# A change to a kernel

A Trainium2 kernel in Tile for eight cores. Each change is traced through the code before it is run; then its result is given, and at the end why.

## The inputs

From the reference program:

~~~python
D_MODEL = 1024
BATCH = 1
SEQ = 256
DEPTH = 2
HEAD_DIM = 64
ROT_DIM = HEAD_DIM // 4
ROPE_THETA = 500000.0
QBLOCK = 128
EPS = 1e-6
MLA_HEADS = 8
MLA_Q_RANK = 256
MLA_KV_RANK = 128
MLA_NOPE = 64
MLA_ROPE = 32
MLA_V = 64
DIL_GROUPS = ((128, 1), (512, 4), (2048, 16))
DIL_HEADS = 4
DSA_HEADS = 8
IDX_HEADS = 8
IDX_DIM = 64
TOPK_MAX = 256
IN_SIZES = (MLA_Q_RANK, MLA_KV_RANK, MLA_ROPE,
            3 * DIL_HEADS * HEAD_DIM, 3 * DIL_HEADS * HEAD_DIM, 3 * DIL_HEADS * HEAD_DIM,
            DSA_HEADS * HEAD_DIM, HEAD_DIM, HEAD_DIM, IDX_HEADS * IDX_DIM, IDX_DIM, IDX_HEADS)
C_IN = sum(IN_SIZES)
N_BRANCH = 3
N_GROUPS = 4
EXPERTS_PER_GROUP = 8
N_EXPERTS = N_GROUPS * EXPERTS_PER_GROUP
TOP_K_SUB = 2
D_EXPERT = 256
kernel_name = "hybrid_mla_dilated_dsa_hmoe_deepnorm"
F32 = jnp.float32
_drawn_inputs = setup_float32
def setup_float32(seed: int = 0) -> dict:
    key = jax.random.key(0)
    ks = jax.random.split(key, 24)
    L, D = DEPTH, D_MODEL
    beta = (8 * DEPTH) ** -0.25
    def nrm(k, shape, scale):
        return jax.random.normal(k, shape, F32) * scale
    return {
        "x": nrm(ks[0], (BATCH, SEQ, D), 1.0),
        "w_in": nrm(ks[1], (L, D, C_IN), D ** -0.5),
        "q_norm_g": 1.0 + nrm(ks[2], (L, MLA_Q_RANK), 0.01),
        "w_uq": nrm(ks[3], (L, MLA_Q_RANK, MLA_HEADS * (MLA_NOPE + MLA_ROPE)), MLA_Q_RANK ** -0.5),
        "kv_norm_g": 1.0 + nrm(ks[4], (L, MLA_KV_RANK), 0.01),
        "w_ukv": nrm(ks[5], (L, MLA_KV_RANK, MLA_HEADS * (MLA_NOPE + MLA_V)), MLA_KV_RANK ** -0.5),
        "w_gate": nrm(ks[6], (L, D, N_BRANCH * D), D ** -0.5),
        "b_gate": nrm(ks[7], (L, N_BRANCH * D), 0.01),
        "w_a": nrm(ks[8], (L, MLA_HEADS * MLA_V, D), beta * (MLA_HEADS * MLA_V) ** -0.5),
        "w_b": nrm(ks[9], (L, DIL_HEADS * HEAD_DIM, D), beta * (DIL_HEADS * HEAD_DIM) ** -0.5),
        "w_c": nrm(ks[10], (L, DSA_HEADS * HEAD_DIM, D), beta * (DSA_HEADS * HEAD_DIM) ** -0.5),
        "w_o": nrm(ks[11], (L, D, D), beta * D ** -0.5),
        "ln1_g": 1.0 + nrm(ks[12], (L, D), 0.01),
        "ln1_b": nrm(ks[13], (L, D), 0.01),
        "w_group": nrm(ks[14], (L, D, N_GROUPS), D ** -0.5),
        "b_group": nrm(ks[15], (L, N_GROUPS), 0.01),
        "w_sub": nrm(ks[16], (L, D, N_EXPERTS), D ** -0.5),
        "b_sub": nrm(ks[17], (L, N_EXPERTS), 0.01),
        "w1": nrm(ks[18], (L, N_EXPERTS, D, D_EXPERT), D ** -0.5),
        "w3": nrm(ks[19], (L, N_EXPERTS, D, D_EXPERT), D ** -0.5),
        "w2": nrm(ks[20], (L, N_EXPERTS, D_EXPERT, D), beta * D_EXPERT ** -0.5),
        "ln2_g": 1.0 + nrm(ks[21], (L, D), 0.01),
        "ln2_b": nrm(ks[22], (L, D), 0.01),
    }
def setup_float32(seed=0):
    import zlib
    import numpy as np
    out = dict(_drawn_inputs(seed))
    spreads = {}
    factors = {'q_norm_g': 8.0,
     'kv_norm_g': 8.0,
     'b_gate': 8.0,
     'ln1_g': 3.029,
     'ln1_b': 2.994,
     'b_group': 7.02,
     'b_sub': 8.0,
     'ln2_g': 3.394,
     'ln2_b': 3.534}
    for name, (base, spread) in spreads.items():
        noise = np.random.default_rng([zlib.crc32(name.encode()), seed]).standard_normal(out[name].shape)
        drawn = base * np.exp(spread * noise) if base else spread * noise
        out[name] = jnp.asarray(drawn.astype(out[name].dtype))
    for name, factor in factors.items():
        out[name] = (out[name] * factor).astype(out[name].dtype)
    return out
def setup_inputs():
    return {k: jnp.asarray(v).astype(jnp.bfloat16) for k, v in setup_float32(0).items()}
~~~

## The kernel

This version passes the check below. Parts that the changes do not touch are left out, as marked.

~~~python
import numpy as np
import ml_dtypes
from concourse import mybir
import concourse.bass as bass
from concourse.expressions import smin, smax
G = [list(range(8))]
AF = mybir.ActivationFunctionType
OP = mybir.AluOpType
AX = mybir.AxisListType
BF = mybir.dt.bfloat16
F16 = mybir.dt.float16
F32 = mybir.dt.float32
ALPHA = 4.0 ** 0.25
NEG = -1.0e30
SENT = -3.0e38
EPS = 1e-6
K = 1024
ORDER = """
P P J P P L M X J M G J M G G J M k4 M k2 M k8 V V M k2 D M k2 M k4 D M k4 D M k4 M k2 B B S k8 S k4 S k2 B
"""
CORES = ("core_a", "core_b", "hbm")
def input_shard_spec():
    return {
        "w_gate": (None, None, CORES),
        "b_gate": (None, CORES),
        "w1": (None, CORES, None, None),
        "w3": (None, CORES, None, None),
        "w2": (None, CORES, None, None),
    }
def rope_tables():
    t = np.arange(256, dtype=np.float64)
    inv_p = 500000.0 ** (-np.arange(0, 16, 2, dtype=np.float64) / 16)
    inv_m = 500000.0 ** (-np.arange(0, 32, 2, dtype=np.float64) / 32)
    ap = t[:, None] * inv_p[None]
    am = t[:, None] * inv_m[None]
    return np.cos(ap), np.sin(ap), np.cos(am), np.sin(am)
def build_tables():
    cp, sp, cm, sm = rope_tables()
    rope_units = set(range(36, 45))
    for g in range(3):
        rope_units |= set(range(12 * g, 12 * g + 8))
    itab = np.zeros((128, 2, 256))
    for p in range(128):
        d = p % 64
        f = d % 8
        itab[p, 0] = cp[:, f] if d < 16 else 1.0
        if d < 16:
            itab[p, 1] = -sp[:, f] if d < 8 else sp[:, f]
    tab = np.zeros((8, 128, 2, 3, 256), np.float64)
    tab[:, :, 0] = 1.0
    for u in rope_units:
        r, i, h = u // 6, (u % 6) // 2, u % 2
        tab[r, 64 * h:64 * h + 64, :, i] = itab[0:64]
# ... lines 54 to 81 left out
    for pp in range(128):
        dd = pp % 32
        f = dd % 16
        ctab[pp, 0] = cm[:, f]
        ctab[pp, 1] = -sm[:, f] if dd < 16 else sm[:, f]
    cols["ktab"] = ctab.reshape(128, 512)
    cols["krt"] = np.concatenate([ctab[0:32, 0], ctab[0:32, 1], np.zeros((64, 256))])
# ... lines 89 to 95 left out
def kernel(tc, ins, outs):
# ... lines 97 to 109 left out
    with es:
# ... lines 111 to 114 left out
        reg = es.enter_context(tc.sbuf_pool(name="reg", bufs=1))
        tmp = es.enter_context(tc.sbuf_pool(name="tmp", bufs=1))
        psp = es.enter_context(tc.psum_pool(name="psp", bufs=5))
        psa = es.enter_context(tc.psum_pool(name="psa", bufs=1))
        psw = es.enter_context(tc.psum_pool(name="psw", bufs=1))
        def ps(name, dt=F32, n=512):
            return psp.tile([128, n], dt, name=name, tag="mm")
        def ps2(name):
            return psa.tile([128, 1024], F32, name=name, tag="acc")
        xn = reg.tile([128, 2, 1024], BF, name="xn", offset=0)
        nc.sync.dma_start(out=xn[:], in_=ins["x"][0].rearrange("(a p) d -> p a d", p=128))
        cc = cst.tile([128, const_np.shape[1]], F16, name="cc")
        nc.sync.dma_start(out=cc[:], in_=d_const[:, :])
        def C(k):
            o, n = off[k]
            return cc[:, o:o + n]
        W = [dict(), dict()]
        def touch(dst, src):
            if src is not None:
                nc.gpsimd.tensor_copy(dst, src)
        def load_proj(l, gate=None):
            win = wp2.tile([128, 8, 384], BF, name="win")
            touch(win[0:1, 0, 0:1], gate)
            src = ins["w_in"][l].rearrange("(k p) c -> p k c", p=128)
            nc.sync.dma_start(out=win[:], in_=src[:, :, bass.ds(wstart, 384)])
            W[l]["win"] = win
        def load_idx(l, gate=None):
            wx = wp2.tile([128, 8, 584], BF, name="wx")
            touch(wx[0:1, 0, 0:1], gate)
            nc.sync.dma_start(out=wx[:], in_=ins["w_in"][l].rearrange("(k p) c -> p k c", p=128)[:, :, 3360:3944])
            W[l].update(wx=wx)
        def prep_idx(l):
            wx = W[l]["wx"]
            wik = wp2.tile([128, 8, 2, 64], BF, name="wik")
            for j in range(2):
                nc.gpsimd.tensor_copy(wik[:, :, j, :], wx[:, :, 512:576])
            W[l].update(wik=wik)
        def load_gate(l, gate=None):
            wg = wp2.tile([128, 8, 384], BF, name="wg")
            touch(wg[0:1, 0, 0:1], gate)
            nc.sync.dma_start(out=wg[:], in_=ins["w_gate"][l].rearrange("(k p) c -> p k c", p=128))
            W[l].update(wg=wg)
        def load_mla(l, gate=None):
            wl = wp2.tile([128, 8, 448], BF, name="wl")
            touch(wl[0:1, 0, 0:1], gate)
            nc.sync.dma_start(out=wl[:, :, 0:416], in_=ins["w_in"][l].rearrange("(k p) c -> p k c", p=128)[:, :, 0:416])
            wuq = wp1.tile([128, 2, 768], BF, name="wuq")
            touch(wuq[0:1, 0, 0:1], gate)
            nc.sync.dma_start(out=wuq[:], in_=ins["w_uq"][l].rearrange("(k p) c -> p k c", p=128))
            wukv = wp1.tile([128, 1024], BF, name="wukv")
            touch(wukv[0:1, 0:1], gate)
            nc.sync.dma_start(out=wukv[:], in_=ins["w_ukv"][l])
            W[l].update(wl=wl, wuq=wuq, wukv=wukv)
        def prep_mla(l):
            wl, wuq, wukv = (W[l][n_] for n_ in ("wl", "wuq", "wukv"))
            nc.gpsimd.tensor_copy(wl[:, :, 416:432], wl[:, :, 400:416])
            nc.gpsimd.tensor_copy(wl[:, :, 432:448], wl[:, :, 384:400])
            wkv = wp2.tile([128, 2, 8, 64], BF, name="wkv")
            wk = wukv[:].rearrange("p (h s d) -> p h s d", h=8, s=2)
            for j in range(2):
                nc.gpsimd.tensor_copy(wkv[:, j], wk[:, :, j, :])
            psX = ps("psX", BF, 1024)
            for m in range(4):
                nc.tensor.transpose(psX[:, m * 128:(m + 1) * 128], wkv[:, 0, 2 * m:2 * m + 2].rearrange("p h d -> p (h d)"), identb[:])
            wkT = wp2.tile([128, 4, 128], BF, name="wkT")
            nc.any.tensor_copy(wkT[:].rearrange("p m d -> p (m d)"), psX[:, 0:512])
            wqn = wp2.tile([128, 2, 8, 64], BF, name="wqn")
            wqr = wp2.tile([128, 2, 2, 8, 32], BF, name="wqr")
            wq = wuq[:].rearrange("p k (h d) -> p k h d", h=8)
            nc.gpsimd.tensor_copy(wqn[:], wq[:, :, :, 0:64])
            nc.gpsimd.tensor_copy(wqr[:, 0], wq[:, :, :, 64:96])
            nc.gpsimd.tensor_copy(wqr[:, 1, :, :, 0:16], wq[:, :, :, 80:96])
            nc.gpsimd.tensor_copy(wqr[:, 1, :, :, 16:32], wq[:, :, :, 64:80])
            W[l].update(wkv=wkv, wkT=wkT, wqn=wqn, wqr=wqr)
        def load_router(l, gate=None):
            wr = wp2.tile([128, 8, 36], BF, name="wr")
            br = wp2.tile([32, 36], BF, name="br")
            touch(wr[0:1, 0, 0:1], gate)
            touch(wr[0:1, 0, 4:5], gate)
            touch(br[0:1, 0:1], gate)
            touch(br[0:1, 4:5], gate)
            nc.sync.dma_start(out=wr[:, :, 0:4], in_=ins["w_group"][l].rearrange("(k p) c -> p k c", p=128))
            nc.sync.dma_start(out=wr[:, :, 4:36], in_=ins["w_sub"][l].rearrange("(k p) c -> p k c", p=128))
            nc.sync.dma_start(out=br[:, 0:4], in_=ins["b_group"][l:l + 1].to_broadcast([32, 4]))
            nc.sync.dma_start(out=br[:, 4:36], in_=ins["b_sub"][l:l + 1].to_broadcast([32, 32]))
            W[l].update(wr=wr, br=br)
        def load_out(l, gate=None):
            wabc = wp1.tile([128, 10, 1024], BF, name="wabc")
            wo = wp1.tile([128, 8, 1024], BF, name="wo")
            for k, (a, b) in {"w_a": (0, 4), "w_b": (4, 6), "w_c": (6, 10)}.items():
                touch(wabc[0:1, a, 0:1], gate)
                nc.sync.dma_start(out=wabc[:, a:b], in_=ins[k][l].rearrange("(k p) c -> p k c", p=128))
            for h in range(2):
                touch(wo[0:1, 4 * h, 0:1], gate)
                nc.sync.dma_start(out=wo[:, 4 * h:4 * h + 4], in_=ins["w_o"][l, 512 * h:512 * h + 512].rearrange("(k p) c -> p k c", p=128))
            W[l].update(wabc=wabc, wo=wo)
        def load_moe13(l, gate=None):
            w1 = wp1.tile([128, 4, 8, 256], BF, name="w1")
            w3 = wp1.tile([128, 4, 8, 256], BF, name="w3")
            for e in range(4):
                touch(w1[0:1, e, 0, 0:1], gate)
                touch(w3[0:1, e, 0, 0:1], gate)
                nc.sync.dma_start(out=w1[:, e], in_=ins["w1"][l, e].rearrange("(k p) c -> p k c", p=128))
                nc.sync.dma_start(out=w3[:, e], in_=ins["w3"][l, e].rearrange("(k p) c -> p k c", p=128))
            W[l].update(w1=w1, w3=w3)
        def load_moe2(l, gate=None):
            w2 = wp1.tile([128, 4, 2, 1024], BF, name="w2")
            for e in range(4):
                touch(w2[0:1, e, 0, 0:1], gate)
                nc.sync.dma_start(out=w2[:, e], in_=ins["w2"][l, e].rearrange("(k p) c -> p k c", p=128))
            W[l].update(w2=w2)
        identb = cst.tile([128, 128], BF, name="identb")
        nc.vector.tensor_copy(identb[:], C("ident"))
        load_proj(0)
        wz = cst.tile([128, 512], BF, name="wz")
        nc.vector.memset(wz[:], 0.0)
        rt = cst.tile([128, 2, 3, 256], F16, name="rt")
        nc.sync.dma_start(out=rt[:], in_=d_tab[bass.ds(pid128, 128)].rearrange("p (a i t) -> p a i t", a=2, i=3))
        load_idx(0)
        load_gate(0)
        load_mla(0)
        mk = cst.tile([128, 4, 256], BF, name="mk")
        nc.sync.dma_start(out=mk[:], in_=d_mask[bass.ds(pid128, 128)].rearrange("p (a t) -> p a t", a=4))
        eye = cst.tile([128, 128], F32, name="eye")
        nc.sync.dma_start(out=eye[:], in_=d_eye[:, :])
        load_router(0)
        vb = cst.tile([128, 128], BF, name="vb")
        nc.vector.memset(vb[:], 0.0)
        nc.gpsimd.dma_start(out=vb[64:70, :], in_=ins["b_gate"][:, :].flatten().rearrange("(a p) -> a p", p=128))
        nc.gpsimd.dma_start(out=vb[70:74, :], in_=ins["q_norm_g"][:, :].flatten().rearrange("(a p) -> a p", p=128))
        nc.gpsimd.dma_start(out=vb[74:76, :], in_=ins["kv_norm_g"][:, :])
        for j, k in enumerate(("ln1_g", "ln1_b", "ln2_g", "ln2_b")):
            nc.gpsimd.dma_start(out=vb[16 * j:16 * j + 16, :], in_=ins[k][:, :].flatten().rearrange("(a p) -> a p", p=128))
        onesD = cst.tile([128, 3, 128], F32, name="onesD")
        nc.vector.memset(onesD[:, 0], 1.0 / 1024)
        nc.vector.memset(onesD[:, 1], 1.0 / 256)
        nc.vector.memset(onesD[:, 2], 1.0 / 128)
        ones32 = cst.tile([32, 128], F16, name="ones32")
        nc.vector.memset(ones32[:], 1.0)
        QBd = cst.tile([128, 3, 256], F16, name="QBd")
        QBc = cst.tile([128, 2, 128], F16, name="QBc")
        QBi = cst.tile([128, 2, 128], F16, name="QBi")
        QBq = cst.tile([128, 2, 4, 2, 32], F16, name="QBq")
        rep = cst.tile([64, 128], F32, name="rep")
        nc.vector.tensor_scalar(rep[:], C("delta")[0:64], 0.0, None, OP.is_gt)
        for t_ in (QBd, QBc, QBi, QBq):
            nc.gpsimd.memset(t_[:], 0.0)
        xg = act.tile([128, 8, 8, 32], F16, name="xg")
        for a in range(2):
            xps = ps("xps", BF, 1024)
            for t in range(8):
                nc.tensor.transpose(xps[:, t * 128:(t + 1) * 128], xn[:, a, t * 128:(t + 1) * 128], identb[:])
            for r in range(4):
                nc.vector.tensor_copy(
                    xg[:, 4 * a + r], xps[:].rearrange("p (t r c) -> p r t c", t=8, r=4)[:, r])
        x16 = act.tile([128, 8, 32], F16, name="x16")
        nc.vector.tensor_copy(x16[:].rearrange("p t c -> p (t c)"), xg[:].rearrange("p r t c -> p (r t c)")[:, bass.ds(pid * 256, 256)])
        ax = act.tile([128, 8, 32], F32, name="ax")
        nc.vector.tensor_scalar(ax[:].rearrange("p t c -> p (t c)"),
                                xg[:].rearrange("p r t c -> p r (t c)")[:, bass.ds(pid, 1), :].squeeze(1) if False else
                                xg[:].rearrange("p r t c -> p (r t c)")[:, bass.ds(pid * 256, 256)],
                                ALPHA, None, OP.mult)
        vps = ps("vps", BF, 1024)
        nc.tensor.transpose(vps[:, 0:128], vb[:], identb[:])
        pv = cst.tile([128, 128], F32, name="pv")
        nc.vector.tensor_copy(pv[:], vps[:, 0:128])
        hb = cst.tile([128, 6], F32, name="hb")
        nc.vector.tensor_scalar(hb[:], pv[:, 64:70], 0.5, None, OP.mult)
        def bcast(o, i, how, pat):
            with tc.collective(replica_groups=G, shared_outs=[o], sems=1) as c:
                inc = c.remote_dma_broadcast_einops(o, i, remote_sem=c.sems[0], **{how: pat})
                c.wait_inc(c.sems[0], inc, acquire=[o])
        def gather_x(x16):
            xg_ = act.tile([128, 8, 8, 32], F16, name="xg")
            bcast(xg_[:].rearrange("p r t c -> p r (t c)"), x16[:].rearrange("p t c -> p (t c)"),
                  "repeat", "R p f -> S p R f")
            return xg_
        I32 = mybir.dt.int32
        def rsqrt(v, n, name):
            y = tmp.tile([128, n], F32, name="rsy" + name)
            t = tmp.tile([128, n], F32, name="rst" + name)
            nc.vector.tensor_scalar(t[:].bitcast(I32), v.bitcast(I32), 1, None, OP.logical_shift_right)
            nc.vector.tensor_scalar(y[:].bitcast(I32), t[:].bitcast(I32), -1.0, float(0x5F3759DF), OP.mult, OP.add)
            for _ in range(2):
                nc.vector.scalar_tensor_tensor(t[:], y[:], -0.5, v, OP.mult, OP.mult)
                nc.vector.tensor_mul(t[:], t[:], y[:])
                nc.vector.scalar_tensor_tensor(y[:], t[:], 1.5, y[:], OP.add, OP.mult)
            return y
        def layer_norm(rr, goff, boff, l):
            nc.scalar.activation(rr[:, 1], rr[:, 0], AF.Square)
            red = tmp.tile([128, 2, 32], F32, name="red")
            for j in range(2):
                nc.vector.tensor_reduce(red[:, j], rr[:, j].rearrange("p t c -> p c t"), AX.X, OP.add)
            sp_ = ps("lnps")
            nc.tensor.matmul(sp_[:, 0:64], lhsT=onesD[:, 0], rhs=red[:].rearrange("p a c -> p (a c)"), start=True, stop=True)
            mu = tmp.tile([128, 32], F32, name="mu")
            nc.vector.tensor_copy(mu[:], sp_[:, 0:32])
            msq = tmp.tile([128, 32], F32, name="msq")
            nc.vector.tensor_mul(msq[:], mu[:], mu[:])
            var = tmp.tile([128, 32], F32, name="var")
            nc.vector.scalar_tensor_tensor(var[:], sp_[:, 32:64], EPS, msq[:], OP.add, OP.subtract)
            rstd = rsqrt(var[:], 32, "l")
            xc = reg.tile([128, 8, 32], F32, name="xc", offset=25 * K)
            nc.gpsimd.tensor_sub(xc[:], rr[:, 0], mu[:].unsqueeze(1).to_broadcast([128, 8, 32]))
            nc.gpsimd.tensor_mul(xc[:], xc[:], pv[:, goff + 8 * l:goff + 8 * l + 8].unsqueeze(2).to_broadcast([128, 8, 32]))
            nc.vector.tensor_mul(xc[:], xc[:], rstd[:].unsqueeze(1).to_broadcast([128, 8, 32]))
            bb = pv[:, boff + 8 * l:boff + 8 * l + 8].unsqueeze(2).to_broadcast([128, 8, 32])
            x16 = act.tile([128, 8, 32], F16, name="x16")
            nc.vector.tensor_add(x16[:], xc[:], bb)
            xo = act.tile([128, 8, 32], F32, name="xo")
            nc.vector.tensor_add(xo[:], xc[:], bb)
            ax_ = act.tile([128, 8, 32], F32, name="ax")
            nc.scalar.mul(ax_[:], xo[:], ALPHA)
            return x16, xo, ax_
        def softmax2(psS, name, dt=F16):
            nm = tmp.tile([128, 2], F32, name="nm" + name, tag="nm")
            nc.vector.tensor_reduce(nm[:], psS, AX.X, OP.max, negate=True)
            P = reg.tile([128, 2, 256], dt, name="P" + name, offset=20 * K if name == "a" else 24 * K)
            sm = tmp.tile([128, 2], F32, name="sm" + name, tag="sm")
            for q in range(2):
                nc.scalar.activation(P[:, q], psS[:, q], AF.Exp, bias=nm[:, q:q + 1], accum_out=sm[:, q:q + 1])
            rs = tmp.tile([128, 2], F32, name="rs" + name, tag="rs")
            nc.vector.reciprocal(rs[:], sm[:])
            for q in range(2):
                nc.vector.tensor_scalar(P[:, q], P[:, q], rs[:, q:q + 1], None, OP.mult)
            return P
        def transposed(P, name, dt=F16):
            psT = ps("psT" + name, dt, 512)
            idn = C("ident") if dt == F16 else eye[:]
            for q in range(2):
                for k in range(2):
                    nc.tensor.transpose(psT[:, (2 * q + k) * 128:(2 * q + k + 1) * 128], P[:, q, k * 128:(k + 1) * 128], idn)
            PT = reg.tile([128, 2, 2, 128], dt, name="PT" + name, offset=22 * K if name == "a" else 25 * K)
            nc.scalar.copy(PT[:].rearrange("p q k c -> p (q k c)"), psT[:, 0:512])
            return PT
        warm = psw.tile([128, 512], F32, name="warm")
        def keep(n):
            for _ in range(n):
                nc.tensor.matmul(warm[:], lhsT=identb[:], rhs=wz[:], start=True, stop=True)
        own = bass.ds(pid32, 32)
        hs = [slice(0, 64), slice(64, 128)]
        def input_proj(l, xg, x16):
            win = W[l]["win"]
            P4 = act.tile([128, 3, 256], F16, name="P4")
            A = []
            for a, n in ((0, 2), (2, 1)):
# ... lines 361 to 366 left out
                A16 = reg.tile([128, n * 256], F16, name="A16", offset=(16 + a) * K)
# ... lines 368 to 370 left out
            for (a, n), A16 in zip(((0, 2), (2, 1)), A):
                pr = ps("prot")
                nc.tensor.matmul(pr[:, 0:n * 256], lhsT=C("rot"), rhs=A16[:], start=True, stop=True)
                tt1 = reg.tile([128, n * 256], F16, name="tt1", offset=(17 + a) * K)
                tt2 = reg.tile([128, n * 256], F16, name="tt2", offset=(20 + a // 2) * K)
# ... lines 376 to 378 left out
                if a:
                    PA = reg.tile([128, 8, 3, 256], F16, name="PA", offset=0)
# ... lines 381 to 384 left out
        def gates(l, xg):
            wg = W[l]["wg"]
            Gs = act.tile([128, 8, 3, 32], F32, name="Gs")
# ... lines 388 to 396 left out
            GT = act.tile([128, 8, 3, 32], F32, name="GT")
# ... lines 398 to 400 left out
        def indexer(l, xg, x16):
            wx, wik = W[l]["wx"], W[l]["wik"]
            psJ = ps("psJ")
            for k in range(8):
                nc.tensor.matmul(psJ[:, 0:256].rearrange("p (r c) -> p r c", r=8), lhsT=wik[:, k].rearrange("p a d -> p (a d)"),
                                 rhs=xg[:, :, k, :], start=(k == 0), stop=(k == 7))
            for m in range(4):
                for k in range(8):
                    nc.tensor.matmul(psJ[:, 256 + 32 * m:288 + 32 * m], lhsT=wx[:, k, 128 * m:128 * m + 128], rhs=x16[:, k],
                                     start=(k == 0), stop=(k == 7))
            for k in range(8):
                nc.tensor.matmul(psJ[0:8, 384:416], lhsT=wx[:, k, 576:584], rhs=x16[:, k], start=(k == 0), stop=(k == 7))
            J16 = tmp.tile([128, 384], F16, name="J16")
            nc.scalar.copy(J16[:], psJ[:, 0:384])
            iw8 = tmp.tile([8, 32], F16, name="iw8")
            nc.scalar.copy(iw8[:], psJ[0:8, 384:416])
            yield
            psJr = ps("psJr")
            nc.tensor.matmul(psJr[:, 0:384], lhsT=C("rot"), rhs=J16[:], start=True, stop=True)
            it = C("itab").rearrange("p (a t) -> p a t", a=2)
            J1 = reg.tile([128, 384], F16, name="J1", offset=22 * K)
            J2 = reg.tile([128, 384], F16, name="J2", offset=23 * K)
            for j, (o, i) in enumerate(((J1, J16[:]), (J2, psJr[:, 0:384]))):
                nc.vector.tensor_mul(o[:, 0:256], i[:, 0:256], it[:, j])
                nc.vector.tensor_mul(o[:, 256:384].rearrange("p (m c) -> p m c", m=4), i[:, 256:384].rearrange("p (m c) -> p m c", m=4),
                                     it[:, j, own].unsqueeze(1).to_broadcast([128, 4, 32]))
            ik = tmp.tile([128, 256], F16, name="ik")
            nc.vector.tensor_add(ik[:], J1[:, 0:256], J2[:, 0:256])
            for h in range(2):
                nc.vector.tensor_add(QBi[hs[h]].rearrange("p q (m b c) -> p (q m) b c", m=2, b=2)[:, :, h, :],
                                     J1[hs[h], 256:384].rearrange("p (m c) -> p m c", m=4), J2[hs[h], 256:384].rearrange("p (m c) -> p m c", m=4))
            yield
            psI = ps("psI")
            for q in range(2):
                nc.tensor.matmul(psI[:, q * 256:(q + 1) * 256], lhsT=QBi[:, q], rhs=ik[:], start=True, stop=True)
            rel = reg.tile([128, 2, 256], F32, name="rel", offset=16 * K)
            nc.scalar.activation(rel[:].rearrange("p q t -> p (q t)"), psI[:], AF.Relu)
            psW = ps("psW")
            for q in range(2):
                nc.tensor.matmul(psW[:, q * 128:(q + 1) * 128].rearrange("p (h c) -> p h c", h=4), lhsT=C("e8")[0:8, q * 128:(q + 1) * 128],
                                 rhs=iw8[:].unsqueeze(1).to_broadcast([8, 4, 32]), start=True, stop=True)
            iW = tmp.tile([128, 2, 128], F32, name="iW")
            nc.vector.tensor_mul(iW[:], psW[:, 0:256].rearrange("p (q c) -> p q c", q=2),
                                 C("delta").unsqueeze(1).to_broadcast([128, 2, 128]))
            yield
            psS = ps("psS")
            for q in range(2):
                nc.tensor.matmul(psS[:, 0:256], lhsT=iW[:, q], rhs=rel[:, q], start=(q == 0), stop=(q == 1))
            sc = tmp.tile([128, 256], F32, name="sc")
            nc.vector.tensor_add(sc[:], psS[:, 0:256], mk[:, 0])
            m8 = tmp.tile([128, 8], F32, name="m8")
            for it in range(8):
                nc.vector.max(m8[:], sc[:])
                nc.vector.match_replace(sc[:], m8[:], sc[:], SENT)
            sb = tmp.tile([128, 256], BF, name="sb")
            nc.vector.tensor_scalar(sb[:], sc[:], -2.0e38, NEG, OP.is_gt, OP.mult)
            R["sb"] = sb
            yield
        def split(psO, o0, n, OH):
            v = psO[:, 0:n * 64].rearrange("p (m b c) -> p m b c", b=2, c=32)
            for h in range(2):
                nc.scalar.copy(OH[hs[h], 0, o0:o0 + n], v[hs[h], :, h, :])
                nc.vector.tensor_sub(OH[hs[h], 1, o0:o0 + n], v[hs[h], :, h, :], OH[hs[h], 0, o0:o0 + n])
        def mla(l, xg, x16, OH):
            wl = W[l]["wl"]
            psN = ps("psN")
            for k in range(8):
                nc.tensor.matmul(psN[:, 0:256].rearrange("p (r c) -> p r c", r=8), lhsT=wl[:, k, 256:384], rhs=xg[:, :, k, :], start=(k == 0), stop=(k == 7))
            for i in range(2):
                for k in range(8):
                    nc.tensor.matmul(psN[:, 256 + 32 * i:288 + 32 * i], lhsT=wl[:, k, 128 * i:128 * i + 128], rhs=x16[:, k], start=(k == 0), stop=(k == 7))
            lat = reg.tile([128, 320], F32, name="lat", offset=12 * K)
            nc.scalar.copy(lat[:], psN[:, 0:320])
            sq = reg.tile([128, 320], F32, name="sq", offset=26 * K)
# ... lines 475 to 477 left out
            for k in range(8):
                nc.tensor.matmul(psR[0:64, 0:256].rearrange("p (r c) -> p r c", r=8), lhsT=wl[:, k, 384:448], rhs=xg[:, :, k, :], start=(k == 0), stop=(k == 7))
            kr2 = reg.tile([64, 256], F32, name="kr2", offset=13 * K + 256)
            nc.vector.tensor_mul(kr2[:], psR[0:64, 0:256], C("krt")[0:64])
# ... lines 482 to 487 left out
            vk = tmp.tile([128, 34], F32, name="vk")
# ... lines 489 to 494 left out
            kr = reg.tile([128, 256], F32, name="kr", offset=14 * K + 256)
# ... lines 496 to 500 left out
            nq = reg.tile([128, 64], F32, name="nq", offset=15 * K + 256)
# ... lines 502 to 504 left out
            nh = tmp.tile([128, 2, 64], F16, name="nh")
            nc.scalar.copy(nh[:, 0], nq[:])
            nc.vector.tensor_sub(nh[:, 1], nq[:], nh[:, 0])
            ck = tmp.tile([128, 256], F32, name="ck")
# ... lines 509 to 512 left out
            def qmm(o, w):
                n = 0
                for k in range(2):
                    for j in range(2):
                        nc.tensor.matmul(o, lhsT=w[:, k].rearrange("p h d -> p (h d)"), rhs=nh[:, j, 32 * k:32 * k + 32], start=(n == 0), stop=(n == 3))
                        n += 1
# ... lines 519 to 533 left out
            QA = reg.tile([128, 256], F32, name="QA", offset=19 * K)
            nc.scalar.mul(QA[:], psQA[:, 0:256], sca)
            q1 = tmp.tile([128, 2, 2, 32], F32, name="q1")
# ... lines 537 to 539 left out
            QR = reg.tile([128, 2, 4, 32], F32, name="QR", offset=18 * K)
# ... lines 541 to 555 left out
            ckT = tmp.tile([128, 2, 128], F32, name="ckT")
# ... lines 557 to 564 left out
            ol = tmp.tile([128, 2, 256], F16, name="ol")
# ... lines 566 to 575 left out
        def values():
            pa = R["pa"]
            vd = act.tile([128, 2, 7, 128], F16, name="vd")
# ... lines 579 to 588 left out
        def dilated(OH):
            pa = R["pa"]
            dq = pa[:, 0:18].rearrange("p (g s) t -> p g s t", g=3)
            for h in range(2):
                for g in range(3):
                    nc.gpsimd.tensor_scalar(QBd[hs[h], g].rearrange("p (b c) -> p b c", c=32)[:, h::6, :],
                                            dq[hs[h], g, 0:2, own], 0.125, None, OP.mult)
            psD = ps2("psD")
# ... lines 597 to 601 left out
            nmd = tmp.tile([128, 1], F32, name="nmd")
            nc.vector.tensor_reduce(nmd[:], psD[:, 0:768], AX.X, OP.max, negate=True)
            Pd = reg.tile([128, 768], F16, name="Pd", offset=27 * K + 512)
            smd = tmp.tile([128, 1], F32, name="smd")
            nc.scalar.activation(Pd[:], psD[:, 0:768], AF.Exp, bias=nmd[:], accum_out=smd[:])
            rsd = tmp.tile([128, 1], F32, name="rsd")
# ... lines 608 to 613 left out
            PTd = reg.tile([128, 6, 128], F16, name="PTd", offset=29 * K)
# ... lines 615 to 624 left out
        def sparse(OH):
            pa = R["pa"]
            ckd = tmp.tile([128, 256], F16, name="ckd")
            for h in range(2):
                nc.gpsimd.tensor_scalar(QBc[hs[h]].rearrange("p q (m b c) -> p (q m) b c", m=2, b=2)[:, :, h, :],
                                        pa[hs[h], 18:22, own], 0.125, None, OP.mult)
                nc.scalar.copy(ckd[hs[h]], pa[0:64, 22, :])
# ... lines 632 to 648 left out
        def branches(l, OH):
# ... lines 650 to 652 left out
            m3 = reg.tile([128, 3, 256], F32, name="m3", offset=16 * K)
# ... lines 654 to 665 left out
        PE = mybir.EngineType.PE
        with tc.manual_schedule(engines={PE}):
            R = {}
            for l in range(2):
                prep_idx(l)
                OH = act.tile([128, 2, 10, 32], F16, name="OH")
                gens = dict(P=input_proj(l, xg, x16), J=indexer(l, xg, x16), M=mla(l, xg, x16, OH), G=gates(l, xg),
                            V=values(), D=dilated(OH), S=sparse(OH), B=branches(l, OH))
                def loads():
                    load_out(l, R["pa0"])
                    load_moe13(l, R["pa0"])
                    if l == 1:
                        load_moe2(l, R["pa0"])
                for step in ORDER.split():
                    if step == "L":
                        loads()
                    elif step == "X":
                        prep_mla(l)
                    elif step[0] == "k":
                        keep(int(step[1:]))
                    else:
                        next(gens[step], None)
                wr32 = wp2.tile([128, 8, 36], F32, name="wr32")
                nc.gpsimd.tensor_copy(wr32[:], W[l]["wr"][:])
                wo, m3 = W[l]["wo"], R["m3"]
                mT = reg.tile([128, 2, 8, 32], F16, name="mT", offset=19 * K)
                nc.scalar.copy(mT[:, 0].rearrange("p t c -> p (t c)"), m3[:, 0])
                nc.vector.tensor_sub(mT[:, 1].rearrange("p t c -> p (t c)"), m3[:, 0], mT[:, 0].rearrange("p t c -> p (t c)"))
                psM = ps("psM")
                for t in range(8):
                    for k in range(8):
                        for j in range(2):
                            nc.tensor.matmul(psM[:, t * 32:(t + 1) * 32], lhsT=wo[:, k, t * 128:(t + 1) * 128], rhs=mT[:, j, k],
                                             start=(k == 0 and j == 0), stop=(k == 7 and j == 1))
                rr = reg.tile([128, 2, 8, 32], F32, name="rr", offset=23 * K)
                nc.vector.scalar_tensor_tensor(rr[:, 0], psM[:, 0:256].rearrange("p (t c) -> p t c", t=8), 0.5, ax[:], OP.mult, OP.add)
                x16, xo, ax = layer_norm(rr, 0, 16, l)
                xg = gather_x(x16)
                wr, br = wr32, W[l]["br"]
                psL = ps("psL")
                for k in range(8):
                    nc.tensor.matmul(psL[0:32, 0:36], lhsT=xo[:, k], rhs=wr[:, k], start=(k == 0), stop=(k == 7))
                w1, w3 = W[l]["w1"], W[l]["w3"]
                hT = reg.tile([128, 8, 256], F16, name="hT", offset=0)
                def experts(e0, e1):
                    for e in range(e0, e1):
                        for f in range(2):
                            ph = ps("ph")
                            for j, w in enumerate((w1, w3)):
                                for k in range(8):
                                    nc.tensor.matmul(ph[:, j * 256:(j + 1) * 256].rearrange("p (r c) -> p r c", r=8),
                                                     lhsT=w[:, e, k, f * 128:(f + 1) * 128], rhs=xg[:, :, k, :], start=(k == 0), stop=(k == 7))
                            tha = reg.tile([128, 256], F16, name="tha", offset=26 * K + 512 * f)
                            nc.scalar.activation(tha[:], ph[:, 0:256], AF.Tanh, scale=0.5)
                            u = reg.tile([128, 256], F32, name="u", offset=27 * K + 1024 * f)
                            nc.vector.scalar_tensor_tensor(u[:], tha[:], 1.0, ph[:, 0:256], OP.add, OP.mult)
                            nc.vector.tensor_mul(hT[:, 2 * e + f], u[:], ph[:, 256:512])
                lg = tmp.tile([32, 36], F32, name="lg")
                nc.vector.tensor_add(lg[:], psL[0:32, 0:36], br[:])
                gm = tmp.tile([32, 1], F32, name="gm")
                nc.vector.tensor_reduce(gm[:], lg[:, 0:4], AX.X, OP.max)
                gd = tmp.tile([32, 4], F32, name="gd")
                nc.vector.tensor_scalar(gd[:], lg[:, 0:4], gm[:], None, OP.subtract)
                gn = tmp.tile([32, 4], F32, name="gn")
                nc.vector.tensor_scalar(gn[:], gd[:], 0.0, NEG, OP.is_lt, OP.mult)
                sub = tmp.tile([32, 32], F32, name="sub")
                nc.vector.tensor_add(sub[:].rearrange("p (g e) -> p g e", g=4), lg[:, 4:36].rearrange("p (g e) -> p g e", g=4),
                                     gn[:].unsqueeze(2).to_broadcast([32, 4, 8]))
                ge = tmp.tile([32, 4], F32, name="ge")
                gs = tmp.tile([32, 1], F32, name="gs")
                nc.scalar.activation(ge[:], gd[:], AF.Exp, accum_out=gs[:])
                s8 = tmp.tile([32, 8], F32, name="s8")
                nc.vector.max(s8[:], sub[:])
                dv = tmp.tile([32, 1], F32, name="dv")
                nc.vector.tensor_sub(dv[:], s8[:, 0:1], s8[:, 1:2])
                gp = tmp.tile([32, 1], F32, name="gp")
                nc.vector.reciprocal(gp[:], gs[:])
                th = tmp.tile([32, 1], F32, name="th")
                nc.scalar.activation(th[:], dv[:], AF.Tanh, scale=0.5)
                wt = tmp.tile([32, 2], F32, name="wt")
# ... lines 746 to 748 left out
                c1 = tmp.tile([32, 32], F32, name="c1")
                nc.vector.tensor_scalar(c1[:], sub[:], s8[:, 0:1], wt[:, 0:1], OP.is_equal, OP.mult)
                c2 = tmp.tile([32, 32], F32, name="c2")
                nc.vector.tensor_scalar(c2[:], sub[:], s8[:, 1:2], wt[:, 1:2], OP.is_equal, OP.mult)
                c3 = tmp.tile([32, 32], F16, name="c3")
                nc.vector.tensor_add(c3[:], c1[:], c2[:])
                cd = reg.tile([32, 32, 32], F16, name="cd", offset=20 * K)
# ... lines 756 to 758 left out
                cs = reg.tile([128, 8, 128], F16, name="cs", offset=12 * K)
                for h in range(2):
                    nc.tensor.matmul(psE[:, h * 512:(h + 1) * 512], lhsT=ones32[:], rhs=cd[:, 16 * h:16 * h + 16].rearrange("p e c -> p (e c)"), start=True, stop=True)
                    nc.scalar.copy(cs[:, 4 * h:4 * h + 4].rearrange("p s f -> p (s f)"), psE[:, h * 512:(h + 1) * 512])
                cwr = reg.tile([128, 8, 4, 32], F16, name="cwr", offset=14 * K)
                bcast(cwr[:].rearrange("p r e c -> p r (e c)"), cs[:], "rearrange", "R p S f -> S p R f")
                cw0 = cwr[0:1, 0, 0, 0:1]
                if l == 0:
                    load_moe2(0, cw0)
                    load_proj(1, cw0)
                    load_idx(1, cw0)
                    load_gate(1, cw0)
                    load_mla(1, cw0)
                    load_router(1, cw0)
                experts(1, 4)
                w2 = W[l]["w2"]
                for e in range(4):
                    for f in range(2):
                        v = hT[:, 2 * e + f].rearrange("p (r c) -> p r c", r=8)
                        nc.gpsimd.tensor_mul(v, v, cwr[:, :, e, :])
                Y = reg.tile([128, 8, 8, 32], F16, name="Y", offset=4 * K)
                for t2 in range(4):
                    py = ps("py")
                    for t in range(2):
                        for ef in range(8):
                            nc.tensor.matmul(py[:, t * 256:(t + 1) * 256], lhsT=w2[:, ef // 2, ef % 2, (2 * t2 + t) * 128:(2 * t2 + t + 1) * 128],
                                             rhs=hT[:, ef], start=(ef == 0), stop=(ef == 7))
                    for t in range(2):
                        nc.any.tensor_copy(Y[:, :, 2 * t2 + t, :], py[:, t * 256:(t + 1) * 256].rearrange("p (s c) -> p s c", s=8))
                YR = reg.tile([128, 8, 256], F16, name="YR", offset=8 * K)
                bcast(YR[:], Y[:].rearrange("p s t c -> p s (t c)"), "rearrange", "R p S f -> S p R f")
                psF = ps("psF")
                for r in range(8):
                    nc.tensor.matmul(psF[:, 0:256], lhsT=C("ident"), rhs=YR[:, r], start=(r == 0), stop=(r == 7))
                rr = reg.tile([128, 2, 8, 32], F32, name="rr", offset=23 * K)
                nc.vector.tensor_add(rr[:, 0], psF[:, 0:256].rearrange("p (t c) -> p t c", t=8), ax[:])
                x16, xo, ax = layer_norm(rr, 32, 48, l)
                if l == 0:
                    xg = gather_x(x16)
        psZ = ps2("psZ")
        for t in range(8):
            nc.tensor.transpose(psZ[0:32, t * 128:(t + 1) * 128], xo[:, t], eye[:])
        ob = act.tile([32, 1024], BF, name="ob")
        for h in range(2):
            nc.any.tensor_copy(ob[:, h * 512:(h + 1) * 512], psZ[0:32, h * 512:(h + 1) * 512])
        OB = reg.tile([32, 8, 1024], BF, name="OB", offset=0)
        bcast(OB[:], ob[:], "repeat", "R p f -> S p R f")
        nc.sync.dma_start(out=out[0].rearrange("(r p) d -> p r d", p=32), in_=OB[:])
~~~

## The check

Each version is built for the chip and then run in the instruction-level simulator with its race detector on. The run must end, and the outputs must be finite and agree with the reference within bounds. A version can fail by a data race, a semaphore race, a deadlock, NaN or inf, wrong values, a read of memory that it has not written, or a refusal by the build. The simulator fills memory that was never written with NaN and refuses most reads of bytes that still belong to an earlier tile. Tile gives a tile its slot at its first write; tiles of one tag take their slots in the order in which the code first writes them, while other ready work may be reordered; a deadlock over slots is found when the kernel is built. The race detector takes semaphore waits and drains, with what follows from them, as order. Queue order serves between TensorE's matmuls and transposes, except in the row-tile case below; on another engine it does not order a compute instruction's write after an earlier compute instruction's read, whatever the distance. It also counts as data races, when nothing orders them, two engines on one PSUM bank and 32-partition quadrant, reads included; two matmuls from different row tiles of one tiling mode into one bank and quadrant; and two Pool instructions in which different Q7 cores both read or both write the same 16 partitions, the cores being counted from each operand's start partition. A wait on an engine's compute instruction covers its earlier compute instructions. Most reads of SBUF or PSUM bytes last written under another tensor's name are refused, padding included.

## Change 1, to the kernel above

~~~diff
--- before.py
+++ after.py
@@ -16,7 +16,7 @@
 EPS = 1e-6
 K = 1024
 ORDER = """
-P P J P P L M X J M G J M G G J M k4 M k2 M k8 V V M k2 D M k2 M k4 D M k4 D M k4 M k2 B B S k8 S k4 S k2 B
+J M J P J M M P J P P L M G M G X M G M k2 M M V V D k2 M D M S D k2 M S k1 M B B S B
 """
 CORES = ("core_a", "core_b", "hbm")
 def input_shard_spec():
@@ -225,14 +225,14 @@
             W[l].update(w2=w2)
         identb = cst.tile([128, 128], BF, name="identb")
         nc.vector.tensor_copy(identb[:], C("ident"))
-        load_proj(0)
+        load_idx(0)
         wz = cst.tile([128, 512], BF, name="wz")
         nc.vector.memset(wz[:], 0.0)
+        load_proj(0)
         rt = cst.tile([128, 2, 3, 256], F16, name="rt")
         nc.sync.dma_start(out=rt[:], in_=d_tab[bass.ds(pid128, 128)].rearrange("p (a i t) -> p a i t", a=2, i=3))
-        load_idx(0)
+        load_mla(0)
         load_gate(0)
-        load_mla(0)
         mk = cst.tile([128, 4, 256], BF, name="mk")
         nc.sync.dma_start(out=mk[:], in_=d_mask[bass.ds(pid128, 128)].rearrange("p (a t) -> p a t", a=4))
         eye = cst.tile([128, 128], F32, name="eye")
@@ -300,13 +300,15 @@
                 nc.vector.tensor_mul(t[:], t[:], y[:])
                 nc.vector.scalar_tensor_tensor(y[:], t[:], 1.5, y[:], OP.add, OP.mult)
             return y
-        def layer_norm(rr, goff, boff, l):
+        def layer_norm(rr, goff, boff, l, after):
             nc.scalar.activation(rr[:, 1], rr[:, 0], AF.Square)
             red = tmp.tile([128, 2, 32], F32, name="red")
             for j in range(2):
                 nc.vector.tensor_reduce(red[:, j], rr[:, j].rearrange("p t c -> p c t"), AX.X, OP.add)
+            keep(6)
             sp_ = ps("lnps")
             nc.tensor.matmul(sp_[:, 0:64], lhsT=onesD[:, 0], rhs=red[:].rearrange("p a c -> p (a c)"), start=True, stop=True)
+            keep(after)
             mu = tmp.tile([128, 32], F32, name="mu")
             nc.vector.tensor_copy(mu[:], sp_[:, 0:32])
             msq = tmp.tile([128, 32], F32, name="msq")
@@ -433,7 +435,7 @@
             psI = ps("psI")
             for q in range(2):
                 nc.tensor.matmul(psI[:, q * 256:(q + 1) * 256], lhsT=QBi[:, q], rhs=ik[:], start=True, stop=True)
-            rel = reg.tile([128, 2, 256], F32, name="rel", offset=16 * K)
+            rel = reg.tile([128, 2, 256], F32, name="rel", offset=24 * K)
             nc.scalar.activation(rel[:].rearrange("p q t -> p (q t)"), psI[:], AF.Relu)
             psW = ps("psW")
             for q in range(2):
@@ -699,12 +701,13 @@
                                              start=(k == 0 and j == 0), stop=(k == 7 and j == 1))
                 rr = reg.tile([128, 2, 8, 32], F32, name="rr", offset=23 * K)
                 nc.vector.scalar_tensor_tensor(rr[:, 0], psM[:, 0:256].rearrange("p (t c) -> p t c", t=8), 0.5, ax[:], OP.mult, OP.add)
-                x16, xo, ax = layer_norm(rr, 0, 16, l)
+                x16, xo, ax = layer_norm(rr, 0, 16, l, 16)
                 xg = gather_x(x16)
                 wr, br = wr32, W[l]["br"]
                 psL = ps("psL")
                 for k in range(8):
                     nc.tensor.matmul(psL[0:32, 0:36], lhsT=xo[:, k], rhs=wr[:, k], start=(k == 0), stop=(k == 7))
+                keep(3)
                 w1, w3 = W[l]["w1"], W[l]["w3"]
                 hT = reg.tile([128, 8, 256], F16, name="hT", offset=0)
                 def experts(e0, e1):
@@ -792,7 +795,7 @@
                     nc.tensor.matmul(psF[:, 0:256], lhsT=C("ident"), rhs=YR[:, r], start=(r == 0), stop=(r == 7))
                 rr = reg.tile([128, 2, 8, 32], F32, name="rr", offset=23 * K)
                 nc.vector.tensor_add(rr[:, 0], psF[:, 0:256].rearrange("p (t c) -> p t c", t=8), ax[:])
-                x16, xo, ax = layer_norm(rr, 32, 48, l)
+                x16, xo, ax = layer_norm(rr, 32, 48, l, 22 if l == 0 else 0)
                 if l == 0:
                     xg = gather_x(x16)
         psZ = ps2("psZ")
~~~

### Trace

1. Hunks in order.
- ORDER: one more `M`, fewer `k` items, new interleaving; affects every generator, `prep_mla` (X), loads (L), the `mm`/`acc` PSUM tags and the `reg` offsets.
- Preload order: `load_idx(0)`, `load_proj(0)`, `load_mla(0)`, `load_gate(0)`; tiles wx, win, wl, wuq, wukv, wg.
- `layer_norm` gains `after`, with `keep(6)` and `keep(after)` on the `warm` bank.
- `rel` moves from 16K to 24K in `reg`.
- First call passes 16, `keep(3)` is added after the psL matmuls, and the second call passes 22 or 0.

2. Counting ORDER. Old: P 4, J 4, M 12, G 3, V 2, D 3, S 3, B 3, one L, one X. New: P at positions 4, 8, 10, 11 (4); J at 1, 3, 5, 9 (4); M 13; G 3; V 2; D 3; S 3; B 3; one L, one X. The thirteenth M goes through `next(gens[step], None)`. If the generator has ended, it returns None, so the extra M is harmless.

3. L position. `loads()` reads `R["pa0"]`. Input_proj is partly left out. In the old order L came after all four P steps; in the new order L is again after the fourth P. V, D and S read `R["pa"]`, and also come after all four. `R["sb"]` is set in J4, position 9, ahead of the first S. These closures do not depend on hidden yields.

4. X position. Old: `L M X J M`, so X ran between M1 and M2. New: `J M J P J M M P J P P L M G M G X M`. Numbering the Ms: M1 at position 2, M2 at 6, M3 at 7, M4 at 13, M5 at 15, X at 17, M6 at 18. Five mla steps now precede `prep_mla`. Question: does mla read anything that `prep_mla` writes in those steps?

5. What `prep_mla` writes: wkv, wkT, wqn, wqr, and two parts of wl: `nc.gpsimd.tensor_copy(wl[:, :, 416:432], wl[:, :, 400:416])` and `nc.gpsimd.tensor_copy(wl[:, :, 432:448], wl[:, :, 384:400])`. `load_mla` allocates `wl` as [128, 8, 448] but its DMA fills only `out=wl[:, :, 0:416]`; `touch` writes nothing in layer 0 because gate is None. So columns 416 to 447, for all eight k, have `prep_mla` as their only printed writer.

6. What mla reads. The first step reads `wl[:, k, 256:384]` and `wl[:, k, 128 * i:128 * i + 128]`, all below 416, which is loaded. Then come `lat`, the allocation of `sq`, and three left-out lines (475 to 477). Next comes `nc.tensor.matmul(psR[0:64, 0:256]..., lhsT=wl[:, k, 384:448], ...)`. Its 64 stationary columns include 416 to 447.
 How many yields can lie before it? No yield is printed between the top of mla and this matmul. The gap holds three lines, which must at least fill `sq` and create `psR`; that leaves room for about one yield and puts the matmul in M2 at the latest. Even three plain yields would put it in M4. X follows M5, so either way the matmul is written before the copies.

7. First trips in layer 0: k=0 reads wl columns 384 to 447 of its 448-wide row. Columns 384 to 415 come from DMA; 416 to 447 have had no writer. k=4 and k=7 do the same in their own rows. Can the scheduler pull the Pool copies ahead? PE is under `manual_schedule`, so the matmul stays in its code place. Dependencies follow traced order: the read is traced first, so the copies become writes after a read and wait for the matmul. No wait in the other direction exists. The read therefore precedes the write on every schedule.

8. Do the bytes matter? psR rows 32 to 63 receive the product with columns 416 to 447, and `nc.vector.tensor_mul(kr2[:], psR[0:64, 0:256], C("krt")[0:64])` uses all 64 rows; rows 32 to 63 of krt are the sine table for the swapped half. The never-written bytes hold NaN, which would carry into kr2 if the run got that far.

9. Names set in `prep_mla`. wqn, wqr, wkT and wkv are fetched in left-out mla lines. Whether one of those fetches is reached by M5, which would be a missing dictionary key while tracing, cannot be read from the printed lines; it remains open.

10. `rel` at 24K. Size is 2*256*4 = 2048 bytes, so 24K to 26K. It is written in J3 (position 5) and read by the psS matmuls in J4 (position 9). Between them run M2, M3 and P. J1 (22K to 22.75K) and J2 (23K to 23.75K) end below it; sq starts at 26K; lat is 12K to 13.25K, kr2 13.25K to 14.25K, kr 14.25K to 15.25K, nq 15.25K to 15.5K. The printed input_proj tiles lie at 16K to 21.5K and PA at 0 to 12K. The old 16K would have met A16, live among the P steps. The non-"a" P and PT at 24K and 25K, `xc` at 25K and `rr` at 23K come after J4 in code order. The move itself holds.

11. Early xn. `xn` is 4096 bytes at offset 0 and its last transposes precede ORDER; PA reuses it in P. J and M ahead of P touch neither. That range is clean.

12. `keep` in `layer_norm`. `keep` is defined later in `kernel` but before either call, so the name resolves. Each matmul has `start=True, stop=True` on `warm`, which no other engine reads; wz and identb are written before. Two live PSUM tiles never share a bank: five `mm`, two for `acc` and one for `warm` make eight. The psL group is closed before `keep(3)`. The `warm` matmuls are all full-array and in PE order, as the Trainium skill states in its TensorE page that MATMULs start and complete in program order. No fault here.

13. Preload order. All loads write distinct tiles before ORDER, and `wstart` is used the same way one statement later. The early M1 needs only wl, x16 and xg, all written before ORDER.

14. Weighing. Only the X move yields a fault. The psR matmul in layer 0 reads wl columns 416 to 447 before their only writer, on every schedule, and is among the first mla instructions. A missing key in hidden lines is possible but unseen, and NaN downstream is the same fault seen later. The forecast is a refused or flagged read of memory never written.

Verdict before the run: it reads memory that it has not written, or goes out of bounds (chance of passing: 4 in 100).

### Result

The version read memory that it had not written, or went out of bounds.

~~~text
concourse.bass_interp.WorkerFailure: Worker process crashed during simulation: 1 (exit code 1), 2 (exit code 1), 3 (exit code 1), 4 (exit code 1), 5 (exit code 1), 6 (exit code 1), 7 (exit code 1), 8 (exit code 1)
Worker 1 raised RuntimeError: Attempt to read data for sbuf tensor wl_142 (id: 13) accessed memory that's partially uninitialized
(The other workers' errors are in this exception's `raised`, and on stderr.)
~~~

## Trying a fix

Steps 5 to 7 found this: the tensor `wl_142` of Worker 1's message is `wl`, partially uninitialized because columns 416 to 447 await X. The repair must trace `prep_mla`'s two copies into `wl` before the `psR` matmul; X after the first M sufficed originally, so directly before the second M is enough.

~~~diff
--- before.py
+++ after.py
@@ -17,5 +17,5 @@
 K = 1024
 ORDER = """
-J M J P J M M P J P P L M G M G X M G M k2 M M V V D k2 M D M S D k2 M S k1 M B B S B
+J M J P J X M M P J P P L M G M G M G M k2 M M V V D k2 M D M S D k2 M S k1 M B B S B
 """
 CORES = ("core_a", "core_b", "hbm")
~~~

With X ahead of the second M, the Pool copies are traced first and the `psR` matmul waits for them. All inputs of `prep_mla` are loaded before ORDER. `psX` takes one of five `mm` slots earlier, but its copy depends on no later matmul. The remaining risk is the interleaving of M2 and M3 with the P steps: left-out lines could hold `reg` ranges or PSUM slots across them. A pass is more likely than not. Chance of passing: 77 in 100.

The patched version passed the check.

The run confirms the forecast: with `X` traced before the second `M`, the refused read is gone, in the simulator only; the patched version was not run on a chip. The patch cures the fault. It gives up the late place of `X`, so `psX` and its four transposes now precede eleven items that stood before `X` in the change's ORDER, from the second `M` to the second `G`; of these, `L` only loads. Directly after the first `M` is another place. The kept hunks were not tested alone.

## Why change 1 failed

The rule comes from the stated check: a matmul's read of bytes that nothing has written is refused. In the passing kernel these lines were protected by `X` standing between the first and second `M`. That the `psR` matmul is the reader is likely: no other printed `mla` line reads past column 383.

A chip would compute with wrong values too (not run). By the code, leftover bytes would enter `kr2` through the `psR` matmul; the lines that carry `kr2` further are left out.

The trace in hindsight. The trace's forecast was right. One count slips, without effect: step 13 has `wstart` used one statement later, but `load_idx(0)`, the `wz` allocation and its memset now stand before `load_proj(0)`, so it is three.

Steps 5 to 7 decided it. Step 6's "M2 at the latest" rests on three left-out lines. The passing kernel needs at least one yield before the matmul, because `X` ran only after M1 there.

The failing run settles step 9's doubt: simulation began, so no missing key had stopped the tracing with `X` after M5. Step 10, on `rel` at 24K, also leaned on partly hidden `mla` and `input_proj`; the patched version keeps that move, the `keep` calls and the preload order, and passes.

To carry over. When a step order is rearranged, list for each preparation step, whether it or its readers moved, the tile parts that only it writes, here columns beyond what the DMA fills, and check that every reader's step still comes after it in traced order.
